# A change to a kernel

A Trainium2 kernel in Tile. Each change is traced through the code before it is run; then its result is given, and at the end why.

## The inputs

From the reference program:

~~~python
D_MODEL = 1024
BATCH = 1
SEQ = 256
DEPTH = 2
N_MIXERS = 2
N_SSM_LAYERS = (DEPTH + 1) // 2
N_ATTN_LAYERS = DEPTH // 2
SSM_WIDTH = D_MODEL
SSM_GROUP = 16
SSM_GROUPS = SSM_WIDTH // SSM_GROUP
SSM_STATE = 64
DT_MIN = 1e-3
DT_MAX = 1e-1
HEAD_DIM = 128
N_HEADS = D_MODEL // HEAD_DIM
ATTN_WIDTH = N_HEADS * HEAD_DIM
ROT_DIM = HEAD_DIM // 4
ROPE_THETA = 500000.0
MOBA_BLOCK = 256
MOBA_TOPK = 3
Q_CHUNK = 128
NORM_EPS = 1e-6
CHUNK = 64
SUB_CHUNK = 16
POOL_WIDTH = 512
POOL_GROUPS = 4
POOL_WINDOWS = (2, 4, 8, 16)
POOL_GROUP_DIM = POOL_WIDTH // POOL_GROUPS
HGRN_HEADS = 4
HGRN_EXPAND = 128
HGRN_HEAD_DIM = 128
HGRN_FORGET = HGRN_HEADS * HGRN_EXPAND
HGRN_INPUT = HGRN_HEADS * HGRN_HEAD_DIM
N_BRANCHES = 2
D_IN = POOL_WIDTH + 2 * HGRN_FORGET + 2 * HGRN_INPUT + N_BRANCHES * D_MODEL
D_FF = 2816
EPS = 1e-6
_drawn_inputs = setup_inputs
def setup_inputs(seed=0):
    out = dict(first_inputs(seed))
    for name, value in second_inputs(seed + 1).items():
        if name != "x":
            out[name + "_2"] = value
    return out
def setup_inputs(seed=0):
    import zlib
    import numpy as np
    out = dict(_drawn_inputs(seed))
    spreads = {}
    factors = {'norm_g': 5.89,
     'ssm_a_re': 8.0,
     'ssm_b_re': 3.524,
     'ssm_b_im': 3.595,
     'ssm_c_re': 3.57,
     'ssm_c_im': 3.528,
     'ssm_b_glu': 8.0,
     'attn_q_gain': 8.0,
     'attn_k_gain': 8.0,
     'lb_logits_2': 183.042,
     'hgrn_norm_2': 192.795,
     'ffn1_norm_2': 8.0,
     'ffn1_w_gate_2': 3.776,
     'ffn1_w_up_2': 3.54,
     'ffn1_w_down_2': 3.532,
     'mix_norm_2': 32.544,
     'pool_scale_2': 64.0,
     'ffn2_norm_2': 8.0,
     'ffn2_w_gate_2': 3.787,
     'ffn2_w_up_2': 3.546,
     'ffn2_w_down_2': 3.543}
    for name, (base, spread) in spreads.items():
        noise = np.random.default_rng([zlib.crc32(name.encode()), seed]).standard_normal(out[name].shape)
        drawn = base * np.exp(spread * noise) if base else spread * noise
        out[name] = __import__('jax').numpy.asarray(drawn.astype(out[name].dtype))
    for name, factor in factors.items():
        out[name] = (out[name] * factor).astype(out[name].dtype)
    return out
~~~

## The kernel

This version passes the check below. Parts that the changes do not touch are left out, as marked.

~~~python
# ... lines 1 to 4 stand in the diff
from concourse import mybir
F32 = mybir.dt.float32
F32R = mybir.dt.float32r
I32 = mybir.dt.int32
U8 = mybir.dt.uint8
AF = mybir.ActivationFunctionType
ALU = mybir.AluOpType
AX = mybir.AxisListType
PSUM = bass.MemoryType.PSUM
P = 128
T = 256
D = 1024
KC = D // P
EPS = 1e-6
NEG = -3.0e38
LARGE = -1.0e30
TAIL = 2
class Core:
    def __init__(self, tc, ctx):
        self.tc = tc
        self.nc = tc.nc
        self.const = ctx.enter_context(tc.tile_pool(name="const", bufs=1))
        self.wp = ctx.enter_context(tc.tile_pool(name="wp", bufs=4))
        self.ap = ctx.enter_context(tc.tile_pool(name="ap", bufs=1))
        self.ps = ctx.enter_context(tc.tile_pool(name="ps", bufs=4, space=PSUM))
        self.n = 0
# ... lines 31 to 36 stand in the diff
        return self.ap.tile(shape, dtype, tag="e", name=self.name(name), bufs=8)
    def f(self, shape, name, dtype=F32):
        return self.ap.tile(shape, dtype, tag="f", name=self.name(name), bufs=5)
    def big(self, shape, name, dtype=F32):
        return self.ap.tile(shape, dtype, tag="big", name=self.name(name), bufs=1)
    def s(self, shape, name, bufs=4):
        return self.ap.tile(shape, F32, tag="s", name=self.name(name), bufs=8)
    def psum(self, tag, shape, name):
        return self.ps.tile(shape, F32, tag=tag, name=self.name(name), bufs=4)
    def raw(self, src, kc, cols):
        raw = self.wp.tile([P, kc, cols], F32, tag="raw", name=self.name("raw"), bufs=3)
        self.nc.sync.dma_start(raw, src.rearrange("(c p) n -> p c n", p=P))
        return raw
    def slab(self, src, kc, cols):
        nc = self.nc
        raw = self.raw(src, kc, cols)
        hi = self.wp.tile([P, kc, cols], F32R, tag="whi", name=self.name("whi"))
        lo = self.wp.tile([P, kc, cols], F32R, tag="wlo", name=self.name("wlo"))
        nc.scalar.copy(hi, raw)
        nc.vector.tensor_tensor(lo, raw, hi.bitcast(F32), op=ALU.subtract)
# ... lines 57 to 63 left out
    def gemm(self, w, x, kc, col=0):
        acc = self.psum("ps", [P, 2, T], "g")
        for m in range(2):
            c0 = col + m * P
# ... lines 68 to 71 left out
    def gemm_tok(self, w, x, kc):
        acc = self.psum("ps", [P, 2, 256], "gt")
# ... lines 74 to 83 left out
        nc.scalar.activation(hi, x, AF.Copy, scale=g)
# ... lines 85 to 90 left out
        for _ in range(3):
# ... lines 92 to 95 left out
    def col_stats(self, sq, blocks, n):
        nc = self.nc
        st = self.psum("acc", [P, blocks, 2], "st")
# ... lines 99 to 103 left out
    def rows(self, col, blocks):
        ps = self.psum("acc", [P, blocks * P], "row")
        for b in range(blocks):
            self.nc.tensor.matmul(ps[:, b * P:(b + 1) * P], col[:, b:b + 1].broadcast_to([P, P]), self.ident,
                                  start=True, stop=True)
        return ps
    def squares(self, h):
        nc = self.nc
        a = self.f([P, 2, T], "sqa")
        nc.scalar.square(a, h[:, 0:2])
        for k in range(2, KC, 2):
            b = self.f([P, 2, T], "sqb")
            nc.scalar.square(b, h[:, k:k + 2])
            nc.vector.tensor_add(a, a, b)
        nc.vector.tensor_add(a[:, 0], a[:, 0], a[:, 1])
        return a[:, 0]
    def rstd(self, sq, half=False):
        col = self.col_stats(sq, 2, D)
        ps = self.rows(col, 2)
        r = self.ap.tile([P, T], F32, tag="rstd", name=self.name("rstd"), bufs=2)
        self.nc.vector.tensor_copy(r, ps)
        if half:
            r2 = self.ap.tile([P, T], F32, tag="rstd", name=self.name("rstd2"), bufs=2)
            self.nc.scalar.mul(r2, ps, 0.5)
            return col, r, r2
        return col, r
# ... lines 130 to 137 left out
def ffn(K, h, g, w_gate, w_up, w_down):
    nc = K.nc
    NP = w_gate.shape[1] // 256
    xg = K.normed(h, g)
    sq = K.squares(h)
    acc = [K.psum("acc", [P, 2, T], "acc") for _ in range(3)]
    hid = []
    R = None
    def down(j, mp, w, first, last):
        for m in range(2):
            for k in range(2):
                c0 = (2 * mp + m) * P
                K.mm3(acc[mp][:, m], [a[:, k, c0:c0 + P] for a in w], [hid[j][:, i, k] for i in range(2)],
                      first and m == 0 and k == 0, last and m == 1 and k == 1)
    for j in range(NP):
        wg = K.slab(w_gate[:, j * 256:(j + 1) * 256], KC, 256)
        pg = K.gemm(wg, xg, KC)
        if R is None:
            _, R, R05 = K.rstd(sq, True)
            acc.append(K.psum("acc", [P, 2, T], "acc"))
        wu = K.slab(w_up[:, j * 256:(j + 1) * 256], KC, 256)
        pu = K.gemm(wu, xg, KC)
        t = K.f([P, 2, T], "ft")
        nc.vector.tensor_tensor(t, pg, bc2(R), op=ALU.mult)
        nc.scalar.activation(t, t, AF.Silu)
# ... lines 163 to 165 left out
        hid.append(hh)
        if 1 <= j <= NP - TAIL:
            w = K.slab(w_down[(j - 1) * 256:j * 256, :], 2, D)
            for mp in range(4):
                down(j - 1, mp, w, j == 1, False)
    w = [K.slab(w_down[j * 256:(j + 1) * 256, :], 2, D) for j in range(NP - TAIL, NP)]
    for mp in range(4):
        for i, j in enumerate(range(NP - TAIL, NP)):
            down(j, mp, w[i], False, j == NP - 1)
        t = K.f([P, 2, T], "ft")
        nc.vector.tensor_tensor(t, acc[mp], bc2(R05), op=ALU.mult)
        nc.vector.tensor_add(h[:, 2 * mp:2 * mp + 2], h[:, 2 * mp:2 * mp + 2], t)
G = 64
NS = 64
CH = 16
# ... lines 181 to 421 stand in the diff
            for i in range(2):
# ... lines 423 to 459 stand in the diff
            for q in range(4):
                dst, src = y[32 * q:32 * q + 32, 2 * b:2 * b + 2, t], yy[32 * t:32 * t + 32, :, q]
                if t == q:
                    nc.scalar.copy(dst, src)
                elif (t + q) % 2:
# ... lines 465 to 478 stand in the diff
        acc = K.gemm(w, (yhi, ylo), KC)
        t = K.f([P, 2, T], "gl")
        for m in range(2):
            nc.scalar.activation(t[:, m], acc[:, m], AF.Sigmoid, bias=b_glu[:, 2 * s + m:2 * s + m + 1])
        ms = slice(2 * s, 2 * s + 2)
        V.tensor_tensor(t, t, yf[:, ms], op=ALU.mult)
        V.tensor_tensor(t, t, zf[:, ms], op=ALU.mult)
        K.split(ohi[:, ms], olo[:, ms], t)
    for s in range(4):
        w = K.slab(w_out[:, s * 256:(s + 1) * 256], KC, 256)
        acc = K.gemm(w, (ohi, olo), KC)
        for m in range(2):
            hv = h[:, 2 * s + m].rearrange("p (j t) -> p j t", t=L)
            V.tensor_tensor(hv, acc[:, m].rearrange("p (t j) -> p j t", t=L), hv, op=ALU.add)
H = 8
RH = 16
def rope_tables(K, cos_sin, gain, name):
    V = K.nc.vector
    gb = K.s([P, 2, RH], "gb")
    K.nc.gpsimd.dma_start(gb, gain[0:2 * RH].rearrange("(o a c) -> o a c", o=1, a=2).broadcast_to([P, 2, RH]))
    col = K.c([P, 1], name + "c")
    K.nc.gpsimd.dma_start(col, gain.rearrange("(p o) -> p o", o=1))
    V.memset(col[0:2 * RH], 1.0)
    tab = K.c([P, 2, 2, 2, RH], name + "t")
    for cs in range(2):
        for half in range(2):
            V.tensor_tensor(tab[:, cs, half], cos_sin[:, cs], gb[:, half][:, None, :].broadcast_to([P, 2, RH]), op=ALU.mult)
    return tab, col
def attention(K, h, g, w_in, q_rope, k_rope, w_out):
    nc = K.nc
    V = nc.vector
    xg = K.normed(h, g)
    sq = K.squares(h)
    qk = K.big([P, 2, 2, D], "qk")
# ... lines 513 to 515 left out
    v = K.e([P, 2, D], "v")
    z = K.e([P, H, T], "z")
    R = None
    for which, (dst, (tab, gcol)) in enumerate(((qT, q_rope), (kT, k_rope))):
        ss = K.s([P, 2, H], "ss")
        for s in range(4):
            w = K.slab(w_in[:, which * D + s * 256:which * D + (s + 1) * 256], KC, 256)
            acc = K.gemm_tok(w, xg, KC)
            if R is None:
                col, R = K.rstd(sq)
# ... lines 526 to 531 left out
        ms = K.s([P, 2 * H], "ms")
        V.tensor_scalar(ms, ss.rearrange("p t h -> p (t h)"), 1.0 / P, EPS, op0=ALU.mult, op1=ALU.add)
        rs = K.rsqrt(ms, 2 * H)
        x = qk[:, which]
        for tt in range(2):
# ... lines 537 to 543 left out
        V.tensor_tensor(m[0], x1, tb(0, 0), op=ALU.mult)
        V.tensor_tensor(m[1], x2, tb(1, 1), op=ALU.mult)
        V.tensor_tensor(m[2], x2, tb(0, 1), op=ALU.mult)
        V.tensor_tensor(m[3], x1, tb(1, 0), op=ALU.mult)
        V.tensor_tensor(x1, m[0], m[1], op=ALU.subtract)
        V.tensor_tensor(x2, m[2], m[3], op=ALU.add)
        for hh in range(0, H, 2):
            tp = K.psum("acc", [P, 2, 2, P], "tp")
# ... lines 552 to 557 left out
        acc = K.gemm_tok(w, xg, KC)
        for tt in range(2):
            nc.scalar.activation(v[:, tt, s * 256:(s + 1) * 256], acc[:, tt], AF.Copy, scale=col[:, tt:tt + 1])
    scale = float(P) ** -0.5
    pts = []
    for hd in range(H):
# ... lines 564 to 567 left out
        V.tensor_tensor(p, sp, causal, op=ALU.add)
# ... lines 569 to 578 left out
        tp = K.psum("acc", [P, 3 * P], "ptp")
        for i in range(3):
            nc.tensor.transpose(tp[:, i * P:(i + 1) * P], p[:, i * P:(i + 1) * P], K.ident)
        pt = K.f([P, 3 * P], "pt")
# ... lines 583 to 590 left out
    for s in range(4):
        w = K.slab(w_in[:, 3 * D + s * 256:3 * D + (s + 1) * 256], KC, 256)
        acc = K.gemm(w, xg, KC)
        zz = z[:, 2 * s:2 * s + 2]
        V.tensor_tensor(zz, acc, bc2(R), op=ALU.mult)
# ... lines 596 to 603 left out
        acc = K.gemm(w, (ohi, olo), KC)
# ... lines 605 to 608 left out
PAD = 16
def lower_bounds(K, logits):
    nc = K.nc
    V = nc.vector
# ... lines 613 to 628 left out
    V.tensor_scalar(omb, omb, 0.0, None, op0=ALU.max)
# ... lines 630 to 633 left out
        V.tensor_scalar(z, x, 0.0, LARGE, op0=ALU.is_le, op1=ALU.mult)
        V.tensor_add(out[:, i], t, z)
    return [None, out]
def hgrn_pair(K, hp, q, k, b, v, at):
    nc = K.nc
    V = nc.vector
# ... lines 640 to 642 left out
    def diag(pt, masks, lhs=None):
        ps = K.psum("acc", [P, 2, 2, P], "lv")
# ... lines 645 to 655 left out
    for n, s in enumerate((1, 2, 4, 8, 16, 32)):
        E = K.f([P, 2 * T], "E")
# ... lines 658 to 681 left out
    ps = diag(E, None)
    for i in range(2):
        nc.scalar.copy(atd[i][0:64, :, 64:P], ps[0:64, i, :, 64:P])
    ps = K.psum("acc", [P, 2, P], "cr")
# ... lines 686 to 694 left out
def hybrid(K, h, g, w_in, pool_w, pool_scale, lb, hgrn_norm, w_pool, w_hgrn, w_out):
    nc = K.nc
    V = nc.vector
    xg = K.normed(h, g)
    sq = K.squares(h)
    work = K.e([P, HH * 3 * P + 2 * T], "at")
    at = work[:, 0:HH * 3 * P].rearrange("p (h t) -> p h t", h=HH)
# ... lines 702 to 711 left out
    pw = K.f([P, 4, P], "pw")
    nc.gpsimd.dma_start(pw, pool_w.rearrange("g c d -> c g d"))
    R = None
    def proj(col):
        return K.gemm(K.slab(w_in[:, col:col + 256], KC, 256), xg, KC)
    for s in range(2):
        acc = proj(512 + 256 * s)
        if R is None:
            col, R = K.rstd(sq)
        qs = q[:, 2 * s:2 * s + 2]
        V.tensor_tensor(qs, acc, bc2(R), op=ALU.mult)
        nc.scalar.activation(qs, qs, AF.Silu)
    for s in range(2):
        acc = proj(1024 + 256 * s)
        sl = slice(2 * s, 2 * s + 2)
        z, l1 = K.f([P, 2, T], "fz"), K.f([P, 2, T], "l1")
        V.tensor_tensor(z, acc, bc2(R), op=ALU.mult)
        nc.scalar.activation(l1, z, AF.Abs)
        nc.scalar.activation(l1, l1, AF.Exp, scale=-1.0)
# ... lines 731 to 750 left out
        acc = K.gemm_tok(K.slab(w_in[:, 1536 + 256 * s:1792 + 256 * s], KC, 256), xg, KC)
        for tt in range(2):
# ... lines 753 to 755 left out
    for hp in range(2):
        o = hgrn_pair(K, hp, q, k, b, v, at)
        s2 = K.f([P, 2, T], "osq")
# ... lines 759 to 762 left out
        rs = K.col_stats(s2.rearrange("p i t -> p (i t)"), 4, P)
        rp = K.rows(rs, 4)
# ... lines 765 to 769 left out
        acc = proj(256 * s)
        V.tensor_tensor(u[:, 2 * s:2 * s + 2, PAD:], acc, bc2(R), op=ALU.mult)
    for s in range(2):
        acc = proj(2048 + 256 * s)
        V.tensor_tensor(og[:, 2 * s:2 * s + 2], acc, bc2(R), op=ALU.mult)
    gt = K.big([P, 2, KC, T], "gt")
    for s in range(8):
        acc = proj(2560 + 256 * s)
        V.tensor_tensor(gt[:, s // 4, 2 * (s % 4):2 * (s % 4) + 2], acc, bc2(R), op=ALU.mult)
    nc.scalar.activation(og, og, AF.Silu)
    for hp in range(2):
        sl = slice(2 * hp, 2 * hp + 2)
# ... lines 782 to 786 left out
    for i, w in enumerate(WINDOWS):
        nxt = K.e([P, 4, PAD + T], "ws")
        sh = w // 2
        n = PAD - w + 1
        V.tensor_add(nxt[:, i:, w - 1:], prev[:, i:, w - 1:], prev[:, i:, w - 1 - sh:PAD + T - sh])
        V.scalar_tensor_tensor(dd[:, i], nxt[:, i, PAD:], 1.0 / w, u[:, i, PAD:], op0=ALU.mult, op1=ALU.subtract)
        t = K.s([P, PAD], "pe")
        V.tensor_tensor(t, nxt[:, i, PAD:2 * PAD], K.inv[:, i], op=ALU.mult)
        V.tensor_tensor(dd[:, i, 0:PAD], t, u[:, i, PAD:2 * PAD], op=ALU.subtract)
        prev = nxt
    for i in range(0, 4, 2):
        pp = K.psum("acc", [P, 2, T], "pp")
        for j in range(2):
            nc.tensor.matmul(pp[:, j], pw[:, i + j], dd[:, i + j], start=True, stop=True)
# ... lines 801 to 805 left out
    for s in range(2):
        wa = K.slab(w_pool[:, s * 512:(s + 1) * 512], 4, 512)
        wb = K.slab(w_hgrn[:, s * 512:(s + 1) * 512], 4, 512)
        for i in range(2):
            pa = K.gemm(wa, [pl[:, j] for j in range(2)], 4, 256 * i)
            pb = K.gemm(wb, [hn[:, j] for j in range(2)], 4, 256 * i)
            sl = slice(4 * s + 2 * i, 4 * s + 2 * i + 2)
            V.tensor_tensor(gt[:, 0, sl], gt[:, 0, sl], pa, op=ALU.mult)
            V.tensor_tensor(gt[:, 1, sl], gt[:, 1, sl], pb, op=ALU.mult)
            V.tensor_add(gt[:, 0, sl], gt[:, 0, sl], gt[:, 1, sl])
            K.split(mhi[:, sl], mlo[:, sl], gt[:, 0, sl])
    for s in range(4):
        acc = K.gemm(K.slab(w_out[:, s * 256:(s + 1) * 256], KC, 256), (mhi, mlo), KC)
        sl = slice(2 * s, 2 * s + 2)
# ... lines 820 to 826 stand in the diff
    for k in range(0, KC, 2):
        tp = K.psum("acc", [P, 2, 2, P], "xp")
        for i in range(2):
            for tt in range(2):
                nc.tensor.transpose(tp[:, i, tt], xt[tt][:, (k + i) * P:(k + i + 1) * P], K.ident)
        nc.vector.tensor_copy(h[:, k:k + 2], tp.rearrange("p i t c -> p i (t c)"))
    return h
def store(K, h, g, out, norm=True):
    nc = K.nc
    if norm:
        sq = K.squares(h)
        col = K.col_stats(sq, 2, D)
        xg = K.e([P, KC, T], "xg")
        for k in range(KC):
            nc.scalar.activation(xg[:, k], h[:, k], AF.Copy, scale=g[:, k:k + 1])
    else:
        xg = h
        col = K.s([P, 2], "col")
        nc.vector.memset(col, 1.0)
    ot = [K.f([P, D], "ot") for _ in range(2)]
    for k in range(0, KC, 4):
        for tt in range(2):
            tp = K.psum("acc", [P, 4, P], "op")
            for i in range(4):
                nc.tensor.transpose(tp[:, i], xg[:, k + i, tt * P:(tt + 1) * P], K.ident)
            nc.vector.tensor_scalar(ot[tt][:, k * P:(k + 4) * P], tp.rearrange("p i c -> p (i c)"), col[:, tt:tt + 1],
                                    None, op0=ALU.mult)
            nc.sync.dma_start(out[tt * P:(tt + 1) * P, k * P:(k + 4) * P], ot[tt][:, k * P:(k + 4) * P])
def constants():
    p = np.arange(P)
    masks = np.zeros((P, 7, P), np.float32)
    masks[p, 0, p] = 1
    for n in range(6):
        s = 1 << n
        first = (p // s) % 2 == 0
        masks[:, n + 1] = first[:, None] & ~first[None, :] & (p[:, None] // (2 * s) == p[None, :] // (2 * s))
    causal = np.zeros((P, 3, P), np.float32)
    causal[:, 0] = causal[:, 2] = np.where(p[None, :] <= p[:, None], 0.0, NEG)
    half = 16
    freq = np.float32(500000.0) ** (-(np.arange(half, dtype=np.float32) * np.float32(2.0)) / np.float32(32))
    ang = np.arange(T, dtype=np.float32)[:, None] * freq.astype(np.float32)[None, :]
    rope = np.stack([np.cos(ang), np.sin(ang)]).astype(np.float32).reshape(2, 2, P, half).transpose(2, 0, 1, 3)
    inv = np.zeros((P, 4, PAD), np.float32)
    for i, w in enumerate(WINDOWS):
        inv[:, i] = 1.0 / np.minimum(np.arange(1, PAD + 1), w).astype(np.float32)
    eye32 = np.tile(np.eye(32, dtype=np.float32), (4, 1))
    return {"k_ident": np.eye(P, dtype=np.float32), "k_eye32": eye32, "k_masks": masks,
            "k_causal": causal.reshape(P, 3 * P), "k_rope": np.ascontiguousarray(rope), "k_inv": inv}
ROWS = {"ssm_b_glu": 8, "ffn1_norm_2": 16, "mix_norm_2": 16, "ffn2_norm_2": 16, "pool_scale_2": 8, "hgrn_norm_2": 8,
        "final_norm_2": 8}
def body(tc, I, out, ctx, only=None):
    K = Core(tc, ctx)
    nc = K.nc
# ... lines 880 to 895 stand in the diff
        rows = K.f([n, P], "rows")
        at = 0
        for name, m in ROWS.items():
            src = I[name].rearrange("l (m p) -> (l m) p", p=P) if len(I[name].shape) == 2 else I[name].rearrange("(m p) -> m p", p=P)
            nc.gpsimd.dma_start(rows[at:at + m], src)
            at += m
        ps = K.psum("acc", [P, n], "rows")
        nc.tensor.transpose(ps, rows, K.ident[:n, :n])
        cols = K.c([P, n], "cols")
        nc.vector.tensor_copy(cols, ps)
        at = 0
        for name, m in ROWS.items():
            col[name] = cols[:, at:at + m]
            at += m
        K.masks = K.c([P, 7, P], "masks", U8)
        mf = K.f([P, 7, P], "mf")
        K.rope = K.c([P, 2, 2, 16], "rope")
        K.inv = K.c([P, 4, PAD], "inv")
        for t, name in ((mf, "masks"), (K.rope, "rope"), (K.inv, "inv")):
            nc.gpsimd.dma_start(t, I["k_" + name])
        nc.gpsimd.tensor_copy(K.masks, mf)
        K.lbs = lower_bounds(K, I["lb_logits_2"])
        K.qr = rope_tables(K, K.rope, I["attn_q_gain"][0], "qr")
        K.kr = rope_tables(K, K.rope, I["attn_k_gain"][0], "kr")
    def at(name, l, n):
        return col[name][:, l * n:(l + 1) * n]
# ... lines 922 to 930 stand in the diff
    for l in range(2):
        if on(f"ffn1_{l}"):
            ffn(K, h, at("ffn1_norm_2", l, 8), I["ffn1_w_gate_2"][l], I["ffn1_w_up_2"][l], I["ffn1_w_down_2"][l])
        if on(f"mix_{l}"):
            hybrid(K, h, at("mix_norm_2", l, 8), I["w_in_2"][l], I["pool_w_2"][l], at("pool_scale_2", l, 4), K.lbs[l],
                   at("hgrn_norm_2", l, 4), I["w_pool_proj_2"][l], I["w_hgrn_proj_2"][l], I["w_out_2"][l])
        if on(f"ffn2_{l}"):
            ffn(K, h, at("ffn2_norm_2", l, 8), I["ffn2_w_gate_2"][l], I["ffn2_w_up_2"][l], I["ffn2_w_down_2"][l])
    store(K, h, col["final_norm_2"], out[0], only is None)
def kernel(**inputs):
    import concourse.bacc as bacc
    from concourse.bass_utils import run_bass_kernel_spmd
    nc = bacc.Bacc("TRN2", target_bir_lowering=False, num_devices=1)
    arrays = {k: np.ascontiguousarray(v) for k, v in inputs.items()}
    arrays.update(constants())
    arrays = {f"in_{k}_dram": v for k, v in arrays.items()}
    aps = {k[3:-5]: nc.dram_tensor(k, v.shape, mybir.dt.from_np(v.dtype), kind="ExternalInput").ap()
           for k, v in arrays.items()}
    out = nc.dram_tensor("out_0_dram", (1, T, D), F32, kind="ExternalOutput").ap()
    with tile.TileContext(nc) as tc, ExitStack() as ctx:
# ... lines 951 to 953 left out
~~~

## The check

Each version is built for the chip and then run in the instruction-level simulator with its race detector on. The run must end, and the outputs must be finite and agree with the reference within bounds. A version can fail by a data race, a semaphore race, a deadlock, NaN or inf, wrong values, a read of memory that it has not written, or a refusal by the build. The simulator fills memory that was never written with NaN and refuses most reads of bytes that still belong to an earlier tile. Tile gives a tile its slot at its first write; tiles of one tag take their slots in the order in which the code first writes them, while other ready work may be reordered; a deadlock over slots is found when the kernel is built. The race detector takes semaphore waits and drains, with what follows from them, as order. Queue order serves between TensorE's matmuls and transposes, except in the row-tile case below; on another engine it does not order a compute instruction's write after an earlier compute instruction's read, whatever the distance. It also counts as data races, when nothing orders them, two engines on one PSUM bank and 32-partition quadrant, reads included; two matmuls from different row tiles of one tiling mode into one bank and quadrant; and two Pool instructions in which different Q7 cores both read or both write the same 16 partitions, the cores being counted from each operand's start partition. A wait on an engine's compute instruction covers its earlier compute instructions. Most reads of SBUF or PSUM bytes last written under another tensor's name are refused, padding included.

## Change 1, to the kernel above

~~~diff
--- before.py
+++ after.py
@@ -1,4 +1,5 @@
-from contextlib import ExitStack
+from contextlib import ExitStack, contextmanager
+from itertools import zip_longest
 import numpy as np
 import concourse.bass as bass
 import concourse.tile as tile
@@ -31,6 +32,12 @@
     def name(self, s):
         self.n += 1
         return f"{s}_{self.n}"
+    @contextmanager
+    def after(self, *ins):
+        with ExitStack() as st:
+            for i in ins:
+                st.enter_context(self.tc.issue_after(i.ins))
+            yield
     def c(self, shape, name, dtype=F32):
         return self.const.tile(shape, dtype, tag=name, name=name)
     def e(self, shape, name, dtype=F32):
@@ -181,241 +188,293 @@
 L = 4
 J = T // L
 NPR = G // 2
-def ssm_params(K, a_re, a_im, log_dt):
-    nc = K.nc
-    prm = K.f([NPR, 3, P], "prm")
-    nc.scalar.dma_start(prm[:, 0], a_re.rearrange("(q g) p -> q (g p)", g=2))
-    nc.scalar.dma_start(prm[:, 1], a_im.rearrange("(q g) p -> q (g p)", g=2))
-    ldt = K.s([NPR, 2], "ldt")
-    nc.scalar.dma_start(ldt, log_dt.rearrange("(q g) -> q g", g=2))
-    return prm, ldt
-def ssm_tables(K, prm, ldt, raw, cin, dsk, bx):
+def ssm(K, x, g, w_in, a_re, a_im, log_dt, b_re, b_im, c_re, c_im, d_skip, w_glu, rest, b_glu, w_out):
     nc = K.nc
     V = nc.vector
+    ws = []
+    def load():
+        s = len(ws)
+        ws.append(K.raw(w_in[:, s * 256:(s + 1) * 256], KC, 256))
+    xt = [K.f([P, D], "xt") for _ in range(2)]
+    prm = K.f([NPR, 3, P], "prm")
+    ldt = K.s([NPR, 2], "ldt")
+    nc.scalar.dma_start(prm[:, 0], a_re.rearrange("(q g) p -> q (g p)", g=2))
+    nc.sync.dma_start(xt[0], x[0:P])
+    nc.scalar.dma_start(prm[:, 1], a_im.rearrange("(q g) p -> q (g p)", g=2))
+    nc.sync.dma_start(xt[1], x[P:T])
+    nc.scalar.dma_start(ldt, log_dt.rearrange("(q g) -> q g", g=2))
+    gcol = K.c([P, 2, KC], "norm_g")
+    nc.scalar.dma_start(gcol, g.rearrange("l (m p) -> p l m", p=P))
+    load()
+    raw = K.e([P, 2, 2, NPR, CH], "bc")
+    for i, b in enumerate((b_re, b_im)):
+        nc.sync.dma_start(raw[:, 0, i], b.rearrange("(q g) p c -> (g p) q c", g=2))
+    load()
+    cin = K.e([P, 2, KC, 2, NS], "cin")
+    for i, c in enumerate((c_re, c_im)):
+        nc.sync.dma_start(cin[:, i, :, 0], c.rearrange("(m g) c p -> (g c) m p", m=KC))
+    load()
+    dsk = K.s([P, KC], "dsk")
+    nc.gpsimd.dma_start(dsk, d_skip.rearrange("(m c) -> c m", c=P))
+    bx = [K.e([P, 2, 8, L, 2 * CH], "bx") for _ in range(4)]
     for i in range(4):
         nc.gpsimd.memset(bx[i], 0.0)
     nc.gpsimd.tensor_copy(cin[:, :, :, 1], cin[:, :, :, 0])
+    cx = K.e([P, 2, NPR, 2 * CH], "cx")
+    nc.gpsimd.memset(cx, 0.0)
+    cp = [[K.wp.tile([P, 16, L, 2 * CH], F32, tag="wlo", name=K.name("cp")) for _ in range(2)] for _ in range(2)]
+    for i in range(2):
+        for hf in range(2):
+            nc.gpsimd.memset(cp[i][hf], 0.0)
     V.tensor_copy(prm[:, 2].rearrange("q (g p) -> q g p", g=2), ldt[:, :, None].broadcast_to([NPR, 2, NS]))
     pt = K.psum("acc", [P, 3, NPR], "pt")
     for i in range(3):
         nc.tensor.transpose(pt[:, i], prm[:, i], K.ident[:NPR, :NPR])
+    h = K.h
+    for k in range(0, KC, 2):
+        tp = K.psum("acc" if k < 4 else "ps", [P, 2, 2, P], "xp")
+        for i in range(2):
+            for tt in range(2):
+                nc.tensor.transpose(tp[:, i, tt], xt[tt][:, (k + i) * P:(k + i + 1) * P], K.ident)
+        nc.scalar.copy(h[:, k:k + 2], tp.rearrange("p i t c -> p i (t c)"))
+    xg = K.e([P, KC, T], "xg")
+    for k in range(KC):
+        nc.scalar.activation(xg[:, k], h[:, k], AF.Copy, scale=gcol[:, 0, k:k + 1])
+    sq = []
+    for k in range(0, KC, 4):
+        s4 = K.f([P, 4, T], "sq")
+        for i in (0, 2):
+            nc.scalar.square(s4[:, i:i + 2], h[:, k + i:k + i + 2])
+            sq.append(s4[:, i:i + 2])
+    def proj(s):
+        w = ws[s]
+        acc = K.psum("ps", [P, 2, T], "g")
+        for m in range(2):
+            for k in range(KC):
+                nc.tensor.matmul(acc[:, m], w[:, k, m * P:(m + 1) * P], xg[:, k], start=k == 0, stop=k == KC - 1)
+        return acc
+    us = [proj(0)]
     pr = K.f([P, 24, NPR], "pr")
     n = [0]
     def new():
         n[0] += 1
         return pr[:, n[0] - 1]
     lr, li, dt = new(), new(), new()
-    V.tensor_copy(pr[:, 0:3], pt)
-    t0, t1, t2 = (new() for _ in range(3))
+    t0, t1, t2, mag, em, th, r, sn, cm = (new() for _ in range(9))
+    ar, ai, fr, fi, nr, den = (new() for _ in range(6))
     MAGIC = 12582912.0
-    def horner(out, x, coef):
-        V.tensor_scalar(out, x, coef[-1], None, op0=ALU.mult)
+    apow = [K.ap.tile([P, 4, NPR], F32, tag="apow", name=K.name("apow"), bufs=4) for _ in range(4)]
+    stat = []
+    def tt(out, a, b, op=ALU.mult):
+        V.tensor_tensor(out, a, b, op=op)
+    def ts(out, a, s1, s2, op0=ALU.mult, op1=ALU.add):
+        V.tensor_scalar(out, a, s1, s2, op0=op0, op1=op1)
+    def stt(out, a, s, b, op0=ALU.mult, op1=ALU.add):
+        V.scalar_tensor_tensor(out, a, s, b, op0=op0, op1=op1)
+    def horner(out, v, coef):
+        V.tensor_scalar(out, v, coef[-1], None, op0=ALU.mult)
         for c in coef[-2::-1]:
-            V.scalar_tensor_tensor(out, out, c, x, op0=ALU.add, op1=ALU.mult)
-    def expm1(x, two, em):
-        V.tensor_scalar(x, x, 88.0, -87.0, op0=ALU.min, op1=ALU.max)
-        V.tensor_scalar(t0, x, 1.4426950408889634, MAGIC, op0=ALU.mult, op1=ALU.add)
+            yield
+            stt(out, out, c, v, ALU.add, ALU.mult)
+    def expm1(v, two):
+        ts(v, v, 88.0, -87.0, ALU.min, ALU.max)
+        yield
+        ts(t0, v, 1.4426950408889634, MAGIC)
+        yield
         V.tensor_scalar(t0, t0, -MAGIC, None, op0=ALU.add)
-        V.scalar_tensor_tensor(t1, t0, -0.693359375, x, op0=ALU.mult, op1=ALU.add)
-        V.scalar_tensor_tensor(t1, t0, 2.12194440054690583e-4, t1, op0=ALU.mult, op1=ALU.add)
-        horner(em, t1, [1.0, 1 / 2, 1 / 6, 1 / 24, 1 / 120, 1 / 720, 1 / 5040, 1 / 40320])
-        V.tensor_scalar(two.bitcast(I32), t0, 127.0, 8388608.0, op0=ALU.add, op1=ALU.mult)
-    mag, em, th, r, sn, cm = (new() for _ in range(6))
-    expm1(dt, t2, em)
-    V.scalar_tensor_tensor(dt, em, 1.0, t2, op0=ALU.add, op1=ALU.mult)
-    V.tensor_tensor(mag, lr, dt, op=ALU.mult)
-    expm1(mag, t2, em)
-    V.scalar_tensor_tensor(mag, em, 1.0, t2, op0=ALU.add, op1=ALU.mult)
-    V.tensor_tensor(em, em, t2, op=ALU.mult)
-    V.scalar_tensor_tensor(em, t2, -1.0, em, op0=ALU.add, op1=ALU.add)
-    V.tensor_tensor(th, li, dt, op=ALU.mult)
-    V.tensor_scalar(t0, th, 0.15915494309189535, MAGIC, op0=ALU.mult, op1=ALU.add)
-    V.tensor_scalar(t0, t0, -MAGIC, None, op0=ALU.add)
-    V.scalar_tensor_tensor(r, t0, -6.28125, th, op0=ALU.mult, op1=ALU.add)
-    V.scalar_tensor_tensor(r, t0, -0.0019350051879882812, r, op0=ALU.mult, op1=ALU.add)
-    V.scalar_tensor_tensor(r, t0, -3.0199159819842837e-07, r, op0=ALU.mult, op1=ALU.add)
-    V.tensor_scalar(r, r, 0.5, None, op0=ALU.mult)
-    V.tensor_tensor(t0, r, r, op=ALU.mult)
-    fact = [float(np.prod(np.arange(1.0, n + 1))) for n in range(16)]
-    horner(t1, t0, [(-1.0) ** n / fact[2 * n + 1] for n in range(1, 7)])
-    V.scalar_tensor_tensor(sn, t1, 1.0, r, op0=ALU.add, op1=ALU.mult)
-    horner(t2, t0, [(-1.0) ** n / fact[2 * n] for n in range(1, 8)])
-    V.tensor_scalar(t2, t2, 1.0, 2.0, op0=ALU.add, op1=ALU.mult)
-    ar, ai = new(), new()
-    V.tensor_tensor(t1, t2, sn, op=ALU.mult)
-    V.tensor_tensor(ai, t1, mag, op=ALU.mult)
-    V.tensor_tensor(t1, sn, sn, op=ALU.mult)
-    V.scalar_tensor_tensor(cm, t1, -2.0, mag, op0=ALU.mult, op1=ALU.mult)
-    V.tensor_add(ar, mag, cm)
-    fr, fi, nr, den = (new() for _ in range(4))
-    V.tensor_add(nr, em, cm)
-    V.tensor_tensor(t0, lr, lr, op=ALU.mult)
-    V.tensor_tensor(t1, li, li, op=ALU.mult)
-    V.tensor_add(den, t0, t1)
-    V.reciprocal(den, den)
-    V.tensor_tensor(t0, nr, lr, op=ALU.mult)
-    V.tensor_tensor(t1, ai, li, op=ALU.mult)
-    V.tensor_add(t0, t0, t1)
-    V.tensor_tensor(fr, t0, den, op=ALU.mult)
-    V.tensor_tensor(t0, ai, lr, op=ALU.mult)
-    V.tensor_tensor(t1, nr, li, op=ALU.mult)
-    V.tensor_tensor(t0, t0, t1, op=ALU.subtract)
-    V.tensor_tensor(fi, t0, den, op=ALU.mult)
-    apow = []
-    wr, wi = ar, ai
-    for i in range(4):
-        pw = K.ap.tile([P, 4, NPR], F32, tag="apow", name=K.name("apow"), bufs=4)
-        nr_, ni_ = pw[:, 0], pw[:, 3]
-        V.tensor_tensor(t0, wr, wr, op=ALU.mult)
-        V.tensor_tensor(t1, wi, wi, op=ALU.mult)
-        V.tensor_tensor(ni_, wr, wi, op=ALU.mult)
-        V.tensor_tensor(nr_, t0, t1, op=ALU.subtract)
-        V.tensor_scalar(ni_, ni_, 2.0, None, op0=ALU.mult)
-        V.tensor_copy(pw[:, 1], nr_)
-        V.tensor_scalar(pw[:, 2], ni_, -1.0, None, op0=ALU.mult)
-        apow.append(pw)
-        wr, wi = nr_, ni_
-    def cmul(out, x, zr, zi):
+        yield
+        stt(t1, t0, -0.693359375, v)
+        yield
+        stt(t1, t0, 2.12194440054690583e-4, t1)
+        yield
+        yield from horner(em, t1, [1.0, 1 / 2, 1 / 6, 1 / 24, 1 / 120, 1 / 720, 1 / 5040, 1 / 40320])
+        ts(two.bitcast(I32), t0, 127.0, 8388608.0, ALU.add, ALU.mult)
+    def powers():
+        V.tensor_copy(pr[:, 0:3], pt)
+        yield
+        yield from expm1(dt, t2)
+        yield
+        stt(dt, em, 1.0, t2, ALU.add, ALU.mult)
+        yield
+        tt(mag, lr, dt)
+        tt(th, li, dt)
+        yield
+        yield from expm1(mag, t2)
+        yield
+        stt(mag, em, 1.0, t2, ALU.add, ALU.mult)
+        tt(em, em, t2)
+        ts(t0, th, 0.15915494309189535, MAGIC)
+        yield
+        stt(em, t2, -1.0, em, ALU.add, ALU.add)
+        V.tensor_scalar(t0, t0, -MAGIC, None, op0=ALU.add)
+        yield
+        stt(r, t0, -6.28125, th)
+        yield
+        stt(r, t0, -0.0019350051879882812, r)
+        yield
+        stt(r, t0, -3.0199159819842837e-07, r)
+        yield
+        V.tensor_scalar(r, r, 0.5, None, op0=ALU.mult)
+        yield
+        tt(t0, r, r)
+        yield
+        fact = [float(np.prod(np.arange(1.0, i + 1))) for i in range(16)]
+        for _ in zip_longest(horner(t1, t0, [(-1.0) ** i / fact[2 * i + 1] for i in range(1, 7)]),
+                             horner(t2, t0, [(-1.0) ** i / fact[2 * i] for i in range(1, 7)])):
+            yield
+        yield
+        stt(sn, t1, 1.0, r, ALU.add, ALU.mult)
+        ts(t2, t2, 1.0, 2.0, ALU.add, ALU.mult)
+        yield
+        tt(t1, t2, sn)
+        tt(t2, sn, sn)
+        tt(den, lr, lr)
+        tt(ai, t1, mag)
+        stt(cm, t2, -2.0, mag, ALU.mult, ALU.mult)
+        tt(t0, li, li)
+        tt(ar, mag, cm, ALU.add)
+        tt(nr, em, cm, ALU.add)
+        tt(den, den, t0, ALU.add)
+        tt(t2, ai, li)
+        V.reciprocal(den, den)
+        tt(t1, nr, lr)
+        tt(t0, ai, lr)
+        tt(t1, t1, t2, ALU.add)
+        tt(t2, nr, li)
+        tt(fr, t1, den)
+        tt(t0, t0, t2, ALU.subtract)
+        yield
+        tt(fi, t0, den)
+    def squarings():
+        wr, wi = ar, ai
+        for i in range(4):
+            pw = apow[i]
+            tt(t0, wr, wr)
+            tt(t1, wi, wi)
+            tt(pw[:, 3], wr, wi)
+            tt(pw[:, 0], t0, t1, ALU.subtract)
+            V.tensor_scalar(pw[:, 3], pw[:, 3], 2.0, None, op0=ALU.mult)
+            V.tensor_copy(pw[:, 1], pw[:, 0])
+            V.tensor_scalar(pw[:, 2], pw[:, 3], -1.0, None, op0=ALU.mult)
+            wr, wi = pw[:, 0], pw[:, 3]
+    def norm():
+        V.tensor_add(sq[0], sq[0], sq[1])
+        yield
+        V.tensor_add(sq[2], sq[2], sq[3])
+        yield
+        V.tensor_add(sq[0], sq[0], sq[2])
+        yield
+        V.tensor_add(sq[0][:, 0], sq[0][:, 0], sq[0][:, 1])
+        yield
+        st = K.psum("acc", [P, 2, 2], "st")
+        for i in range(2):
+            nc.tensor.matmul(st[:, i], sq[0][:, 0, i * P:(i + 1) * P], K.ones[:, 0:2], start=True, stop=True)
+        ms = K.s([P, 2], "ms")
+        V.tensor_scalar(ms, st[:, :, 0], 1.0 / D, EPS, op0=ALU.mult, op1=ALU.add)
+        yield
+        y, a = K.s([P, 2], "rs"), K.s([P, 2], "ra")
+        V.tensor_scalar(y.bitcast(I32), ms.bitcast(I32), -0.5, 1597463007.0, op0=ALU.mult, op1=ALU.add)
+        yield
+        for _ in range(3):
+            tt(a, ms, y)
+            yield
+            stt(a, a, -0.5, y, ALU.mult, ALU.mult)
+            yield
+            stt(y, a, 1.5, y, ALU.add, ALU.mult)
+            yield
+        rp = K.rows(y, 2)
+        R = K.ap.tile([P, T], F32, tag="rstd", name=K.name("rstd"), bufs=2)
+        V.tensor_copy(R, rp)
+        stat.append(R)
+    pw = powers()
+    for _ in range(34):
+        next(pw)
+    nm = norm()
+    for _ in pw:
+        next(nm, None)
+    for _ in nm:
+        pass
+    R = stat[0]
+    for i in range(2):
+        for m0 in range(0, KC, 4):
+            ct = K.psum("acc", [P, 4, P], "ct")
+            for m in range(4):
+                nc.tensor.transpose(ct[:, m], cin[:, i, m0 + m], K.ident)
+            for gg in range(2):
+                s = slice(gg * NS, (gg + 1) * NS)
+                nc.scalar.copy(raw[s, 1, i, 4 * m0:4 * m0 + 16],
+                               ct[s].rearrange("p m (q g c) -> p (m q) g c", g=2, c=CH)[:, :, gg])
+    def cmul(out, v, zr, zi):
         m1, m2 = K.f([P, 2, NPR, CH], "m1"), K.f([P, 2, NPR, CH], "m2")
-        br, bi = (z[:, None, :, None].broadcast_to([P, 2, NPR, CH]) for z in (zr, zi))
-        V.tensor_tensor(m1, x, br, op=ALU.mult)
-        V.tensor_tensor(m2, x, bi, op=ALU.mult)
+        br, bi = (c[:, None, :, None].broadcast_to([P, 2, NPR, CH]) for c in (zr, zi))
+        V.tensor_tensor(m1, v, br, op=ALU.mult)
+        V.tensor_tensor(m2, v, bi, op=ALU.mult)
         V.tensor_tensor(out[:, 0], m1[:, 0], m2[:, 1], op=ALU.subtract)
         V.tensor_tensor(out[:, 1], m1[:, 1], m2[:, 0], op=ALU.add)
     bp = K.big([P, 2, L, NPR, CH], "bp")
     def spread(t):
         for i in range(2):
             for q8 in range(4):
-                for g in range(2):
-                    s = slice(g * NS, (g + 1) * NS)
-                    nc.scalar.copy(bx[q8][s, i, :, t, g * CH:(g + 1) * CH], bp[s, i, t, q8 * 8:q8 * 8 + 8])
+                for gg in range(2):
+                    s = slice(gg * NS, (gg + 1) * NS)
+                    nc.scalar.copy(bx[q8][s, i, :, t, gg * CH:(gg + 1) * CH], bp[s, i, t, q8 * 8:q8 * 8 + 8])
+    def perm(ap):
+        return ap.rearrange("p (j t) -> p t j", t=L)
+    u2 = K.e([P, KC, 4, J], "u2")
+    def evac_u(s):
+        u = K.f([P, 2, L, J], "u")
+        for m in range(2):
+            V.tensor_tensor(u[:, m], perm(us[s][:, m]), perm(R), op=ALU.mult)
+        for t in range(L):
+            for q in range(4):
+                src, dst = u[32 * q:32 * q + 32, :, t], u2[32 * t:32 * t + 32, 2 * s:2 * s + 2, q]
+                if t == q or s == 3 and (t + q) % 2:
+                    nc.scalar.copy(dst, src)
+                else:
+                    nc.sync.dma_start(dst, src)
     cmul(bp[:, :, 3], raw[:, 0], fr, fi)
+    squarings()
     spread(3)
-    for t in (2, 1, 0):
-        cmul(bp[:, :, t], bp[:, :, t + 1], ar, ai)
-        spread(t)
-    cx = K.e([P, 2, NPR, 2 * CH], "cx")
-    nc.gpsimd.memset(cx, 0.0)
-    for i in range(2):
-        for m0 in range(0, KC, 4):
-            ct = K.psum("acc", [P, 4, P], "ct")
-            for m in range(4):
-                nc.tensor.transpose(ct[:, m], cin[:, i, m0 + m], K.ident)
-            for g in range(2):
-                s = slice(g * NS, (g + 1) * NS)
-                nc.scalar.copy(raw[s, 1, i, 4 * m0:4 * m0 + 16],
-                               ct[s].rearrange("p m (q g c) -> p (m q) g c", g=2, c=CH)[:, :, g])
-    for i in range(2):
-        for g in range(2):
-            s = slice(g * NS, (g + 1) * NS)
-            nc.scalar.mul(cx[s, i, :, g * CH:(g + 1) * CH], raw[s, 1, i], 1.0 - 2.0 * i)
+    evac_u(0)
+    load()
+    us.append(proj(1))
+    cmul(bp[:, :, 2], bp[:, :, 3], ar, ai)
+    spread(2)
+    us.append(proj(2))
+    evac_u(1)
+    load()
+    cmul(bp[:, :, 1], bp[:, :, 2], ar, ai)
+    spread(1)
+    us.append(proj(3))
+    evac_u(2)
+    load()
+    cmul(bp[:, :, 0], bp[:, :, 1], ar, ai)
+    spread(0)
     vt = [[K.wp.tile([P, 16, P], F32, tag="whi", name=K.name("vt")) for _ in range(2)] for _ in range(2)]
     for m in range(KC):
+        if m == 2:
+            evac_u(3)
+            load()
         for i in range(2):
             vp = K.psum("acc", [P, 4, P], "vp")
             for q in range(4):
                 nc.tensor.transpose(vp[:, q], bx[m // 2][:, i, 4 * (m % 2) + q].rearrange("p t c -> p (t c)"), K.ident)
             nc.scalar.copy(vt[i][m // 4][:, 4 * (m % 4):4 * (m % 4) + 4], vp)
-    def within():
-        ks = []
-        for hf in range(2):
-            kps = K.psum("acc", [P, 4, L, 2 * CH], "kps")
-            for m in range(4 * hf, 4 * hf + 4):
-                for q in range(4):
-                    for i in range(2):
-                        nc.tensor.matmul(kps[32 * q:32 * q + 32, m % 4], cx[:, i, 4 * m + q], bx[m // 2][:, i, 4 * (m % 2) + q],
-                                         start=i == 0, stop=i == 1)
-            k = K.f([P, 4, 7, 2 * CH], "ks")
-            nc.gpsimd.memset(k[:, :, 4:7], 0.0)
-            nc.scalar.copy(k[:, :, 0:3], kps[:, :, 0:3])
-            for m in range(4):
-                V.scalar_tensor_tensor(k[:, m, 3], K.eye32, dsk[:, 4 * hf + m:4 * hf + m + 1], kps[:, m, 3],
-                                       op0=ALU.mult, op1=ALU.add)
-            ks.append(k)
-        tz = [K.e([P, 4, 4, L, 2 * CH], "tz") for _ in range(2)]
-        for m in range(KC):
-            tp = K.psum("acc", [P, L, P], "tp")
-            kf = ks[m // 4][:, m % 4].rearrange("p a c -> p (a c)")
-            for t in range(L):
-                nc.tensor.transpose(tp[:, t], kf[:, 32 * (3 - t):32 * (3 - t) + P], K.ident)
-            nc.scalar.copy(tz[m // 4][:, m % 4].rearrange("p q t c -> p t q c"), tp.rearrange("p t (q c) -> p t q c", q=4))
-        return tz
-    def read_out():
-        cp = [[K.wp.tile([P, 16, L, 2 * CH], F32, tag="wlo", name=K.name("cp")) for _ in range(2)] for _ in range(2)]
-        for i in range(2):
-            for h in range(2):
-                nc.gpsimd.memset(cp[i][h], 0.0)
-        cur, nxt = raw[:, 1], raw[:, 0]
-        for t in range(L):
-            cmul(nxt, cur, ar, ai)
-            for i in range(2):
-                for h in range(2):
-                    for g in range(2):
-                        s = slice(g * NS, (g + 1) * NS)
-                        nc.scalar.mul(cp[i][h][s, :, t, g * CH:(g + 1) * CH], nxt[s, i, h * 16:h * 16 + 16], 1.0 - 2.0 * i)
-            cur, nxt = nxt, cur
-        return cp
-    return apow, vt, within, read_out
-def ssm(K, h, g, w_in, prm, b_re, b_im, c_re, c_im, d_skip, w_glu, rest, b_glu, w_out):
-    nc = K.nc
-    V = nc.vector
-    ws = []
-    def load(n):
-        for _ in range(n):
-            s = len(ws)
-            ws.append(K.raw(w_in[:, s * 256:(s + 1) * 256], KC, 256))
-    load(1)
-    raw = K.e([P, 2, 2, NPR, CH], "bc")
-    for i, b in enumerate((b_re, b_im)):
-        nc.sync.dma_start(raw[:, 0, i], b.rearrange("(q g) p c -> (g p) q c", g=2))
-    load(1)
-    cin = K.e([P, 2, KC, 2, NS], "cin")
-    for i, c in enumerate((c_re, c_im)):
-        nc.sync.dma_start(cin[:, i, :, 0], c.rearrange("(m g) c p -> (g c) m p", m=KC))
-    dsk = K.s([P, KC], "dsk")
-    nc.gpsimd.dma_start(dsk, d_skip.rearrange("(m c) -> c m", c=P))
-    load(1)
-    xg = K.e([P, KC, T], "xg")
-    for k in range(KC):
-        nc.scalar.activation(xg[:, k], h[:, k], AF.Copy, scale=g[:, k:k + 1])
-    _, R = K.rstd(K.squares(h))
-    bx = [K.e([P, 2, 8, L, 2 * CH], "bx") for _ in range(4)]
-    apow, vt, within, read_out = ssm_tables(K, *prm, raw, cin, dsk, bx)
-    u2 = K.e([P, KC, 4, J], "u2")
-    def perm(ap):
-        return ap.rearrange("p (j t) -> p t j", t=L)
-    def proj(s):
-        if s >= len(ws):
-            load(1)
-        w = ws[s]
-        acc = K.psum("ps", [P, 2, T], "g")
-        for m in range(2):
-            for k in range(KC):
-                nc.tensor.matmul(acc[:, m], w[:, k, m * P:(m + 1) * P], xg[:, k], start=k == 0, stop=k == KC - 1)
-        return acc
-    for s in range(4):
-        acc = proj(s)
-        u = K.f([P, 2, L, J], "u")
-        for m in range(2):
-            V.tensor_tensor(u[:, m], perm(acc[:, m]), perm(R), op=ALU.mult)
-        for t in range(L):
-            for q in range(4):
-                src, dst = u[32 * q:32 * q + 32, :, t], u2[32 * t:32 * t + 32, 2 * s:2 * s + 2, q]
-                if t == q:
-                    nc.scalar.copy(dst, src)
-                else:
-                    nc.sync.dma_start(dst, src)
-    cp = read_out()
+    for i in range(2):
+        for gg in range(2):
+            s = slice(gg * NS, (gg + 1) * NS)
+            nc.scalar.mul(cx[s, i, :, gg * CH:(gg + 1) * CH], raw[s, 1, i], 1.0 - 2.0 * i)
     S = K.big([P, J + 1, 2, NPR], "S")
     nc.gpsimd.memset(S[:, 0], 0.0)
-    def step(out, a, x, v):
-        n, w = x.shape[1], x.shape[3]
+    def step(out, a, v, add):
+        n, w = v.shape[1], v.shape[3]
         m1, m2 = (K.f([P, n, 2, w], "m") if n > 1 else K.s([P, n, 2, w], "m") for _ in range(2))
         br, bi = (c[:, None, :, :].broadcast_to([P, n, 2, w]) for c in (a[:, 0:2], a[:, 2:4]))
-        V.tensor_tensor(m1, x, br, op=ALU.mult)
-        V.tensor_tensor(m2, x[:, :, ::-1], bi, op=ALU.mult)
-        V.tensor_add(m1, m1, v)
+        V.tensor_tensor(m1, v, br, op=ALU.mult)
+        V.tensor_tensor(m2, v[:, :, ::-1], bi, op=ALU.mult)
+        V.tensor_add(m1, m1, add)
         V.tensor_add(out, m1, m2)
+    cur, nxt = raw[:, 1], raw[:, 0]
     for m in range(KC):
         vps = K.psum("acc", [P, 4, 2, J], "vps")
         for q in range(4):
@@ -423,37 +482,64 @@
                 nc.tensor.matmul(vps[:, q, i], vt[i][m // 4][:, 4 * (m % 4) + q], u2[:, m, q], start=True, stop=True)
         for i in range(2):
             nc.scalar.copy(S[:, 1:, i, 4 * m:4 * m + 4].rearrange("p j q -> p q j"), vps[:, :, i])
-        if m % 2:
+        if m % 2 == 0:
+            t = m // 2
+            cmul(nxt, cur, ar, ai)
+            for i in range(2):
+                for hf in range(2):
+                    for gg in range(2):
+                        s = slice(gg * NS, (gg + 1) * NS)
+                        nc.scalar.mul(cp[i][hf][s, :, t, gg * CH:(gg + 1) * CH], nxt[s, i, hf * 16:hf * 16 + 16],
+                                      1.0 - 2.0 * i)
+            cur, nxt = nxt, cur
+        else:
             ps = slice(4 * m - 4, 4 * m + 4)
             a4, a8 = apow[1][:, :, ps], apow[2][:, :, ps]
             step(S[:, 2::2, :, ps], a4, S[:, 1::2, :, ps], S[:, 2::2, :, ps])
             step(S[:, 4::4, :, ps], a8, S[:, 2::4, :, ps], S[:, 4::4, :, ps])
+    ks = []
+    for hf in range(2):
+        kps = K.psum("acc", [P, 4, L, 2 * CH], "kps")
+        for m in range(4 * hf, 4 * hf + 4):
+            for q in range(4):
+                for i in range(2):
+                    nc.tensor.matmul(kps[32 * q:32 * q + 32, m % 4], cx[:, i, 4 * m + q], bx[m // 2][:, i, 4 * (m % 2) + q],
+                                     start=i == 0, stop=i == 1)
+        k = K.f([P, 4, 7, 2 * CH], "ks")
+        nc.gpsimd.memset(k[:, :, 4:7], 0.0)
+        nc.scalar.copy(k[:, :, 0:3], kps[:, :, 0:3])
+        for m in range(4):
+            V.scalar_tensor_tensor(k[:, m, 3], K.eye32, dsk[:, 4 * hf + m:4 * hf + m + 1], kps[:, m, 3],
+                                   op0=ALU.mult, op1=ALU.add)
+        ks.append(k)
     for j in range(0, J, 4):
         step(S[:, j + 4:j + 5], apow[3], S[:, j:j + 1], S[:, j + 4:j + 5])
-    tz = within()
-    z = K.e([P, KC, L, J], "z")
+    tz = [K.e([P, 4, 4, L, 2 * CH], "tz") for _ in range(2)]
+    for m in range(KC):
+        tp = K.psum("acc", [P, L, P], "tp")
+        kf = ks[m // 4][:, m % 4].rearrange("p a c -> p (a c)")
+        for t in range(L):
+            nc.tensor.transpose(tp[:, t], kf[:, 32 * (3 - t):32 * (3 - t) + P], K.ident)
+        nc.scalar.copy(tz[m // 4][:, m % 4].rearrange("p q t c -> p t q c"), tp.rearrange("p t (q c) -> p t q c", q=4))
     yps = [K.psum("acc", [P, 8, J], "yps") for _ in range(4)]
     for b in range(4):
         for q in range(8):
             m = 2 * b + q // 4
             nc.tensor.matmul(yps[b][:, q], tz[m // 4][:, m % 4, q % 4], u2[:, m, q % 4], start=q == 0, stop=False)
-    for s in range(4, 8):
-        acc = proj(s)
-        for m in range(2):
-            zz = z[:, 2 * (s - 4) + m]
-            V.tensor_tensor(zz, perm(acc[:, m]), perm(R), op=ALU.mult)
-    nc.scalar.activation(z, z, AF.Silu)
     y = K.e([P, KC, L, J], "y")
-    for b in range(4):
+    z = K.e([P, KC, L, J], "z")
+    def post(b):
         ps = slice(8 * b, 8 * b + 8)
         a4, a8 = apow[1][:, :, ps], apow[2][:, :, ps]
         step(S[:, 2:J:4, :, ps], a8, S[:, 0:J:4, :, ps], S[:, 2:J:4, :, ps])
         step(S[:, 1:J:2, :, ps], a4, S[:, 0:J:2, :, ps], S[:, 1:J:2, :, ps])
+    def read(b):
         for q in range(8):
             for i in range(2):
                 pr = 8 * b + q
                 nc.tensor.matmul(yps[b][:, q], cp[i][pr // 16][:, pr % 16], S[:, 0:J, i, pr],
                                  start=False, stop=q == 7 and i == 1)
+    def leave(b):
         yy = K.f([P, 2, 4, J], "yy")
         nc.scalar.activation(yy, yps[b].rearrange("p (m q) j -> p m q j", m=2), AF.Gelu_apprx_tanh)
         for t in range(L):
@@ -465,14 +551,37 @@
                     V.tensor_copy(dst, src)
                 else:
                     nc.sync.dma_start(dst, src)
-    rest()
-    b_glu = b_glu()
-    yhi, ylo = K.e([P, KC, T], "yhi", F32R), K.e([P, KC, T], "ylo", F32R)
-    yf = y.rearrange("p m t j -> p m (t j)")
-    for b in range(4):
+    def parts(b):
         s = slice(2 * b, 2 * b + 2)
         K.split(yhi[:, s], ylo[:, s], yf[:, s])
+    yf = y.rearrange("p m t j -> p m (t j)")
     zf = z.rearrange("p m t j -> p m (t j)")
+    yhi, ylo = K.e([P, KC, T], "yhi", F32R), K.e([P, KC, T], "ylo", F32R)
+    gacc = {4: proj(4)}
+    post(0)
+    post(1)
+    read(0)
+    leave(0)
+    read(1)
+    leave(1)
+    post(2)
+    parts(0)
+    read(2)
+    leave(2)
+    post(3)
+    parts(1)
+    read(3)
+    leave(3)
+    parts(2)
+    load()
+    for s in range(4, 8):
+        acc = gacc[4] if s == 4 else proj(s)
+        for m in range(2):
+            V.tensor_tensor(z[:, 2 * (s - 4) + m], perm(acc[:, m]), perm(R), op=ALU.mult)
+    parts(3)
+    nc.scalar.activation(z, z, AF.Silu)
+    yield gcol
+    b_glu = b_glu()
     ohi, olo = K.e([P, KC, T], "ohi", F32R), K.e([P, KC, T], "olo", F32R)
     for s in range(4):
         w = K.slab(w_glu[:, s * 256:(s + 1) * 256], KC, 256)
@@ -820,7 +929,7 @@
         V.tensor_tensor(h[:, sl], acc, h[:, sl], op=ALU.add)
 def load_x(K, x):
     nc = K.nc
-    h = K.c([P, KC, T], "h")
+    h = K.h
     xt = [K.f([P, D], "xt") for _ in range(2)]
     for tt in range(2):
         nc.sync.dma_start(xt[tt], x[tt * P:(tt + 1) * P])
@@ -880,16 +989,11 @@
     K.causal = I["k_causal"]
     K.ident = K.c([P, P], "ident")
     nc.sync.dma_start(K.ident, I["k_ident"])
-    params = None
-    if only in (None, "ssm"):
-        params = ssm_params(K, I["ssm_a_re"][0], I["ssm_a_im"][0], I["ssm_log_dt"][0])
-    h = load_x(K, I["x"][0])
-    norm_g = K.c([P, 2, KC], "norm_g")
-    nc.scalar.dma_start(norm_g, I["norm_g"].rearrange("l (m p) -> p l m", p=P))
+    K.h = h = K.c([P, KC, T], "h")
+    K.ones = K.c([P, 2], "ones")
+    nc.vector.memset(K.ones, 1.0)
     K.eye32 = K.c([P, 32], "eye32")
     nc.gpsimd.dma_start(K.eye32, I["k_eye32"])
-    K.ones = K.c([P, 2], "ones")
-    nc.vector.memset(K.ones, 1.0)
     col = {}
     def rest():
         n = sum(ROWS.values())
@@ -922,9 +1026,18 @@
     def on(name):
         return only is None or only == name
     if on("ssm"):
-        ssm(K, h, norm_g[:, 0], I["ssm_w_in"][0], params, I["ssm_b_re"][0], I["ssm_b_im"][0], I["ssm_c_re"][0],
-            I["ssm_c_im"][0], I["ssm_d"][0], I["ssm_w_glu"][0], rest, lambda: col["ssm_b_glu"], I["ssm_w_out"][0])
+        first = ssm(K, I["x"][0], I["norm_g"], *[I["ssm_" + k][0] for k in
+                    ("w_in", "a_re", "a_im", "log_dt", "b_re", "b_im", "c_re", "c_im", "d", "w_glu")], rest,
+                    lambda: col["ssm_b_glu"], I["ssm_w_out"][0])
+        with tc.manual_schedule():
+            norm_g = next(first)
+            rest()
+        for _ in first:
+            pass
     else:
+        load_x(K, I["x"][0])
+        norm_g = K.c([P, 2, KC], "norm_g")
+        nc.scalar.dma_start(norm_g, I["norm_g"].rearrange("l (m p) -> p l m", p=P))
         rest()
     if on("attn"):
         attention(K, h, norm_g[:, 1], I["attn_w_in"][0], K.qr, K.kr, I["attn_w_out"][0])
~~~

### Trace

1. The hunks in order.
- Imports: `contextmanager`, `zip_longest`.
- `Core.after`: a helper over `issue_after`.
- Main hunk: `ssm_params` and `ssm_tables` merge into a generator `ssm`. It touches tags f, e, s, raw, whi, wlo, big, apow, rstd and PSUM tags acc and ps.
- Next hunk: `vps` loop now holds the `cp` build on even m; `kps`, `tz`, `yps` follow inline; `post`, `read`, `leave` split the old b loop.
- Tail: `parts`, `proj(4..7)`, Silu, then `yield gcol`.
- `load_x` uses `K.h`; `body` makes `K.h` and `K.ones` early and runs the first half of `ssm` plus `rest()` under `tc.manual_schedule()`.

2. Helper and call. `after` is called on no printed line. The call passes 3 + 10 + 3 = 16 arguments. The signature `K, x, g, w_in, a_re, a_im, log_dt, b_re, b_im, c_re, c_im, d_skip, w_glu, rest, b_glu, w_out` has 16 in that order. `rest()` is run by `body` after `next(first)`, and `b_glu = b_glu()` runs after the yield, so `col["ssm_b_glu"]` exists by then.

3. Could code order hold a slot cycle? A cycle needs a first write whose slot is freed only by the same line or a later one. Tag f, 5 slots: prm, xt0, xt1, two `sq` tiles fill it. The sixth is `pr`, first written at `V.tensor_copy(pr[:, 0:3], pt)`; `nc.tensor.transpose(pt[:, i], prm[:, i], ...)` and the `xp` transposes stand before it, freeing three. After `norm` only `pr` stays, so m1, m2 and u rotate over four. Later the two `ks` tiles have their last reads in the transposes for `tz`, before the m pairs of `post` and `yy`. No cycle in f.

4. Tag e, 8 slots of 8192 B: bc, cin, four bx, cx, xg make exactly 8. The ninth, `u2`, is first written in `evac_u(0)`; the last reads of cin are the `ct` transposes, which come earlier. `tz` (two) follow the `kps` matmuls, the last readers of bx and cx, and the last `cmul` on raw. From there xg, u2, tz, tz, y, yhi, ylo, z are 8 at most. `ohi`, `olo` come after xg's last read in `proj(7)`. Closed.

5. Tag raw, 3 slots. Three loads fill it. ws3 is loaded after `proj(0)`. ws4 comes after `proj(1)` and `proj(2)`, ws5 after `proj(3)`, ws6 at `m == 2`: live 4, 5, 6. ws7 would be a fourth, but `gacc = {4: proj(4)}` stands before that `load()`. Indices: 3 + 3 + 1 + 1 = 8 loads, so `ws[7]` exists. wlo holds four cp and whi four vt, each tag with 4 buffers; slabs come after their last readers.

6. Tag big, one slot: `S` first written by `nc.gpsimd.memset(S[:, 0], 0.0)`. The last read of `bp` is in `spread(0)`, before it. Tag s: dsk plus ms, rs, ra, then m pairs, under 8.

7. PSUM, 4 + 4 banks. acc: pt, xp, xp, then st as fourth, with row, ct, vp, vps, kps and tp each evacuated soon after. `yps` takes all four. Does any acc tile start before `leave(3)`? `post` uses none, and `proj` uses ps. The next acc tile is in `rest()`, after all four `leave`. ps: two xp, us0, us1; us2 and us3 follow the xp copies and `evac_u(0)`. Closed.

8. Accumulation in yps: `start=q == 0, stop=False` opens each bank once; columns q = 1..7 find clear bits and overwrite. `read(b)` adds with `start=False`. `proj(4)` lies in a ps bank, so its start cannot clear these bits: the Trainium skill's PSUM page limits a first-matmul clear to the bank written. In `kps`, each quadrant q has its own first matmul at i = 0; its pair is finished before the next start in that quadrant, so a cleared bit costs nothing.

9. Does `for _ in range(34): next(pw)` run out? Yields in `powers`: 1 after the copy; `expm1` gives 5 + 7 = 12, total 13; then 14, 15, 16; second `expm1` 28; then 29, 30, 31, and r gives 32, 33, 34. More remain (35, 36, 5 from the zip, then 42, 43, 44), so no StopIteration. `for _ in pw` finishes `fi`; `for _ in nm` finishes `R`, and `stat[0]` is set.

10. `zip_longest` over two `horner` of 6 coefficients: five yields each, and the sixth next runs both last operations before ending. The cosine series lost n = 7: with |r| at most about 1.571, the term is r^14/14! ≈ 557/8.7e10 ≈ 6e-9, below fp32 rounding.

11. Reuse of temporaries in the dense block. `tt(t1, t2, sn)` then `tt(t2, sn, sn)`; ai = t1·mag; cm = t2·(-2)·mag; t0 = li²; den = lr² + t0; t2 = ai·li; t1 = nr·lr + t2; fr = t1·den; t0 = ai·lr - nr·li; fi = t0·den. `V.reciprocal(den, den)` stands before both uses. This matches the old formulas. `new()` is called 3 + 9 + 6 = 18 times, within 24. The same-engine hazards are tile dependencies, tracked from the accesses.

12. Name shadowing: `for tt in range(2)` in the h loop runs before `def tt`, and no later loop in `ssm` rebinds it. `pr` in `read` and `n` in `step` are local. `k = K.f(...)` is after the last use of k as an index.

13. Norm: `sq[0]` gathers the four pairs, then its two halves, as `squares` did. `st[:, i]` is written for i = 0, 1 with two columns, and `st[:, :, 0]` reads written ones. The Newton step is a = -0.5·ms·y², y = (a + 1.5)·y, correct. `K.ones` is memset in `body` before.

14. raw reuse: `cur, nxt = raw[:, 1], raw[:, 0]`; m = 0 writes raw[:, 0], whose last reader is `cmul(bp[:, :, 3], ...)`; m = 2 writes raw[:, 1], whose reader for cx is earlier. m = 0, 2, 4, 6 give t = 0..3, all of cp. ar and ai are not overwritten by `squarings`, which writes t0, t1 and apow.

15. u2: `evac_u(3)` runs at vt loop m = 2, before any `vps`. For s = 3 `nc.scalar.copy` now moves partitions 32q to 32t, 32 rows, aligned starts. Is that legal on ScalarE? The Trainium skill's SBUF page gives each operand its own start address and one channel count; it does not speak of differing starts there. Both operands span one whole quadrant. No printed rule is broken; a small doubt stays.

16. post and read: `post(b)` completes columns 8b..8b+7 before `read(b)`, and the serial scan over j precedes all. `parts(b)` follows `leave(b)` each time. `z` is wholly written for s = 4..7 before Silu.

17. `rest()` in code order: rows, mf, gb and one acc tile, with all acc banks freed. Part of `lower_bounds` is left out; nothing printed holds more than the tags allow. `gcol` is const and returned for `norm_g[:, 1]`.

18. Weighing: the riskiest new accesses are the fixed-order slots. The first write of `u2` closes on the earlier `ct` transposes of cin, and ws7 closes on `proj(4)`. Residual doubts are the ScalarE partition shift and how manual ordering meets the omitted part of `rest()`. No fault was found; the forecast is that the version passes.

Verdict before the run: it passes the check (chance of passing: 84 in 100).

### Result

The version passed the check.

## Why change 1 passed

A near version deadlocked:

~~~text
DeadlockException: Deadlock detected!
Tile sq_28_162 (needed by I-163, InstActivation from kernel.py::245) is waiting for a slot of tag 'e' of pool 'ap' (bufs=8); all of that tag's slots are held by bc_6_89, bx_11_101, bx_12_102, bx_13_103, bx_14_104, cin_8_94, cx_15_110, xg_25_149.
If the tiles on a line above must be live at the same time, raise bufs= for their tag or give some of them another tag.
  line 1060, in kernel: with tile.TileContext(nc) as tc, ExitStack() as ctx:
~~~

From that version to this one:

~~~diff
--- before.py
+++ after.py
@@ -1,3 +1,4 @@
 from contextlib import ExitStack, contextmanager
+from itertools import zip_longest
 import numpy as np
 import concourse.bass as bass
@@ -241,7 +242,9 @@
         nc.scalar.activation(xg[:, k], h[:, k], AF.Copy, scale=gcol[:, 0, k:k + 1])
     sq = []
-    for k in range(0, KC, 2):
-        sq.append(K.f([P, 2, T], "sq") if k < 4 else K.e([P, 2, T], "sq"))
-        nc.scalar.square(sq[-1], h[:, k:k + 2])
+    for k in range(0, KC, 4):
+        s4 = K.f([P, 4, T], "sq")
+        for i in (0, 2):
+            nc.scalar.square(s4[:, i:i + 2], h[:, k + i:k + i + 2])
+            sq.append(s4[:, i:i + 2])
     def proj(s):
         w = ws[s]
@@ -317,6 +320,6 @@
         yield
         fact = [float(np.prod(np.arange(1.0, i + 1))) for i in range(16)]
-        for _ in zip(horner(t1, t0, [(-1.0) ** i / fact[2 * i + 1] for i in range(1, 7)]),
-                     horner(t2, t0, [(-1.0) ** i / fact[2 * i] for i in range(1, 7)])):
+        for _ in zip_longest(horner(t1, t0, [(-1.0) ** i / fact[2 * i + 1] for i in range(1, 7)]),
+                             horner(t2, t0, [(-1.0) ** i / fact[2 * i] for i in range(1, 7)])):
             yield
         yield
~~~

Slots in `ap` were the tightest point. The check states that a tile gets its slot at its first write; where the order is fixed, as under `tc.manual_schedule()` here, the build fails if all holders of the tag wait on work that is held behind that write.

In the passing version, tag `e` is full after `xg`: `bc`, `cin`, four `bx`, `cx`, `xg` make 8 of 8. The squares stay off it. `s4 = K.f([P, 4, T], "sq")` packs four pairs into two tiles, so tag `f` holds `prm`, two `xt` and two `sq`, exactly 5. The ninth `e` tile is `u2`, first written in `evac_u(0)`, after the `ct` transposes have read `cin` for the last time.

The near version wrote `K.f([P, 2, T], "sq") if k < 4 else K.e([P, 2, T], "sq")`. At k = 4 the square needed a ninth `e` slot. The message names `sq_28_162`, tag `e`, `bufs=8` and these eight holders. None could be released: `cin` waits for the `ct` transposes, `xg` for the projections, and `bc`, the `bx` tiles and `cx` for the table work, all placed after the square in the code. That order is held under `tc.manual_schedule()`, likely the reason nothing could move ahead. The build gives no program, so nothing reaches a chip.

The trace in hindsight. The forecast was right. Steps 3 and 4 decided it: five `f` tiles up to `sq`, exactly eight `e` tiles up to `xg`, and `u2` as the ninth behind the last read of `cin`. Recounted, both totals hold, as do the 8 loads of step 5, the 16 arguments of step 2 and the 34 advances of step 9. Step 15 left a doubt about the `nc.scalar.copy` between quadrants; the run shows only that the build and simulator accept it, and the chip stays not run. Step 17 rested on left-out lines of `lower_bounds`; the pass settles that their slots and order work in this build.

To carry over. When a rewrite keeps more tiles alive at once in a fixed order, count each tag's holders at every new first write, and find the printed last read that frees a slot before the tile that exceeds `bufs`.
